# A change to a kernel

A Trainium2 kernel in raw Bass. Each change is traced through the code before it is run; then its result is given, and at the end why.

## The inputs

From the reference program:

~~~python
D_MODEL = 1024
BATCH = 1
SEQ = 512
DEPTH = 1
ATT_PATTERNS = ((128, 1), (512, 4), (2048, 16))
ATT_GROUPS = len(ATT_PATTERNS)
ATT_HEADS = 8
ATT_HEAD_DIM = 64
ATT_WIDTH = ATT_HEADS * ATT_HEAD_DIM
ATT_BLOCK = 128
RWKV_WIDTH = D_MODEL
RWKV_HEAD_DIM = 64
RWKV_HEADS = RWKV_WIDTH // RWKV_HEAD_DIM
DECAY_LORA = 64
AAA_LORA = 64
GATE_LORA = 160
D_FF = 2816
CONV_WIDTH = 3
N_BRANCHES = 2
ATT_IN = ATT_GROUPS * 3 * ATT_WIDTH
RWKV_IN = 3 * RWKV_WIDTH + DECAY_LORA + AAA_LORA + GATE_LORA
GATE_IN = N_BRANCHES * D_MODEL
N_IN = ATT_IN + RWKV_IN + GATE_IN
RMS_EPS = 1e-6
GN_EPS = 64e-5
CHUNK = 64
Q_BLOCK = 128
MLA_HEADS = 8
MLA_NOPE = 64
MLA_ROPE = 32
MLA_QK = MLA_NOPE + MLA_ROPE
MLA_V = 64
Q_LORA = 256
KV_LORA = 128
ROPE_BASE = 10000.0
CA_HEADS = 8
CA_HEAD_DIM = 64
LEFT_CHUNKS = 8
BAND = (LEFT_CHUNKS + 1) * CHUNK
MAX_REL = 256
MLA_WIDTH = MLA_HEADS * MLA_V
CA_WIDTH = CA_HEADS * CA_HEAD_DIM
N_GROUPS = 4
EXPERTS_PER_GROUP = 8
TOP_K = 2
EXPERT_FF = 256
def setup_inputs(seed=0):
    out = dict(first_inputs(seed))
    for name, value in second_inputs(seed + 1).items():
        if name != "x":
            out[name + "_2"] = value
    return out
def setup_inputs(seed=0):
    import zlib
    import numpy as np
    out = dict(_drawn_inputs(seed))
    spreads = {}
    factors = {'norm1_w': 2.967,
     'b_gate': 4.536,
     'w2': 7.34,
     'a0': 4.233,
     'k_k': 4.53,
     'k_a': 3.9,
     'lnx_w': 4.505,
     'lnx_b': 7.19,
     'conv_b': 3.769,
     'g_mix_2': 4.79,
     'g_q_2': 8.0,
     'g_kv_2': 8.0,
     'b_rg_2': 18.691,
     'b_re_2': 17.972,
     'g_final_2': 7.793,
     'g_ffn_2': 5.404}
    for name, (base, spread) in spreads.items():
        noise = np.random.default_rng([zlib.crc32(name.encode()), seed]).standard_normal(out[name].shape)
        drawn = base * np.exp(spread * noise) if base else spread * noise
        out[name] = __import__('jax').numpy.asarray(drawn.astype(out[name].dtype))
    for name, factor in factors.items():
        out[name] = (out[name] * factor).astype(out[name].dtype)
    return out
~~~

## The kernel

This version passes the check below. Parts that the changes do not touch are left out, as marked.

~~~python
from contextlib import ExitStack
import numpy as np
import concourse.bass as bass
from concourse import mybir
F32 = mybir.dt.float32
F32R = mybir.dt.float32r
I32 = mybir.dt.int32
ACT = mybir.ActivationFunctionType
ALU = mybir.AluOpType
AX = mybir.AxisListType
P = 128
T = 512
D = 1024
KT = D // P
R = 4
SLOT = 2048
# ... lines 17 to 23 left out
SLOTS = 64
# ... lines 25 to 94 left out
def job_made(quad, name, part):
    return quad * NJOBS + JOB_AT[name, part] + 1
def job_bank(name, part):
    return 4 + 2 * (JOB_AT[name, part] % 2)
def job_emptied(quad, i):
    engine = JOBS[i][2]
    return engine, quad * PER_QUAD[engine] + sum(who == engine for _, _, who in JOBS[:i + 1])
class Link:
    def __init__(self, eng, sem):
        self.eng, self.sem, self.n, self.off = eng, sem, 0, 0
# ... lines 105 to 110 left out
def build(nc, a, stop=99):
    with ExitStack() as ctx:
# ... lines 113 to 116 left out
        def sem(name):
            return ctx.enter_context(nc.semaphore(name))
# ... lines 119 to 124 left out
        arena = sb("arena", [P, 37888])
        ps = ctx.enter_context(nc.psum_tensor("ps", [P, 8, 512], F32))
        def area(at, *dims):
            n = int(np.prod(dims))
            v = arena[:, at:at + n]
            if len(dims) == 1:
                return v
            if len(dims) == 2:
                return v.rearrange("p (a b) -> p a b", b=dims[1])
            return v.rearrange("p (a b c) -> p a b c", b=dims[1], c=dims[2])
# ... lines 135 to 209 left out
        OB_PIECES = [(OB[:, k, :], OB_HIGH[:, k, :], OB_LOW[:, k, :]) for k in range(4)]
        M2_PIECES = [(merged2[:, k, :], M2_HIGH[:, k, :], M2_LOW[:, k, :]) for k in range(KT)]
        PIECE_AT = {"OA": 0, "H3": 4, "OB": 12, "M2": 16}
        def out_weight(i):
            m = FIRST["mla_out"] + 4 + i
            size = SLOT // 2 if i < 4 or (i < 12 and i % 2 == 1) else SLOT
            high = OUT_W_HIGH[i % 2 + (2 if i >= 4 else 0)]
            return m, high[:, 0:size], ring[:, m % R, 0:size], W_LOW[:, m % R, 0:size]
        H4_HIGH, H4_LOW = [rounded("h4_" + n, offset_of["arena"] + at * 4, KT, T) for n, at in (("high", 6656), ("low", 10752))]
        IN2_W_HIGH = [rounded(f"in2_w_high_{i}", offset_of["arena"] + at * 4, SLOT)[:, :] for i, at in enumerate((14848, 28672))]
        def in2_weight(i):
            m = FIRST["in2"] + i
            size = SLOT // 2 if i == 2 else SLOT
            return m, IN2_W_HIGH[i % 2][:, 0:size], ring[:, m % R, 0:size], W_LOW[:, m % R, 0:size]
        H2T = area(4096, 4, D)
        H2_HIGH = rounded("h2_high", offset_of["hT"], 4, D)
        H2_LOW = rounded("h2_low", offset_of["arena"] + 4096 * 4, 4, D)
        PICKS = rounded("picks", offset_of["arena"] + 10240 * 4, 2, 4, 2 * SLOTS)
        XE = area(8192, 2, 8, 2 * SLOTS)
        SG, MH, MHT = area(11264, 256), area(11520, 256), area(11776, 2, 2 * SLOTS)
        YO = area(12288, 2, D)
        WR, BRT = area(12288, KT, 36), area(12576, 36)
        RL, LOGITS = area(12672, 4, 36), area(8192, T)
        rt_ = [area(12832 + 160 * i, 160) for i in range(12)]
        C2S = small[:, 88:96]
        mod2 = small[:, 96:144]
        rt_e = area(14880, 20)
        MCON = area(14912, 224)
        BEF, SLOT_NO, ROWS = MCON[:, 0:128], MCON[:, 128:192], MCON[:, 192:224]
        SEL, F1, F2 = [area(15136 + 128 * i_, 4, 32) for i_ in range(3)]
        RK, RM = area(15520, 4, 32), area(15648, 4, 34)
        NRD, SINK = area(15844, 4), area(15848, 12)
        IDX = area(15796, 8).bitcast(mybir.dt.uint32)
        WGT, ROW0, RANK2, RANK_IN, WGT_IN = [area(15804 + 8 * i_, 8) for i_ in range(5)]
        GY, GX = area(16384, 8, D), area(24576, 4, D)
        EXPERT_W = [ring[:, (FIRST["moe"] + i) % R, :] for i in range(R)] + [area(28672 + i * SLOT, SLOT) for i in range(2)]
        SECOND_W = [area(at + i * SLOT, SLOT) for at, count in ((16384, 4), (32768, 2)) for i in range(count)]
        EPSC, GNC, ZERO, ONE, ZSINK = [small[:, i:i + 1] for i in range(5)]
        NM, DEN = [small[:, at:at + 4].rearrange("p (a b) -> p a b", b=2) for at in (6, 10)]
        RD = small[:, 14:16]
        PK = small[:, 144:160].rearrange("p (a b c) -> p a b c", b=2, c=4)
        OMU, OKA, GAIN = small[:, 20:47], small[:, 48:56], small[:, 56:64]
        PLS = [small[:, 64:72], small[:, 72:80]]
        ZERO8 = small[:, 80:88]
        RSTD = sb("rstd", [P, T])[:, :]
        full = [sem(f"full{i}") for i in range(R)]
        half_done = sem("half_done")
        freed = {"A": sem("freed_by_act"), "D": sem("freed_by_dve")}
        act_link, dve_link, pool_link = sem("act_link"), sem("dve_link"), sem("pool_link")
        got_const, got_x, got_lora, got_g2, got_masks, got_x1 = [sem(n) for n in (
            "got_const", "got_x", "got_lora", "got_g2", "got_masks", "got_x1")]
        squared, summed, rooted, normed = sem("squared"), sem("summed"), sem("rooted"), sem("normed")
        first_full = [sem(f"first_block_loaded_{i}") for i in range(8 - FIRST_ON_PE)]
        first_summed, first_columned, first_scaled = sem("first_summed"), sem("first_columns_made"), sem("first_scaled")
        consts_made, columned = sem("consts_made"), sem("columns_made")
        ada_full, ada_used = [sem("ada_even_loaded"), sem("ada_odd_loaded")], sem("ada_used")
        scaled = sem("scaled")
        logged = sem("logarithm_made")
        lora_ready = sem("lora_ready")
        made = sem("made")
        emptA, emptD = sem("emptied_by_act"), sem("emptied_by_dve")
        chan, cum, decay, maskp = sem("chan_ready"), sem("cum_ready"), sem("decay_ready"), sem("masked_by_pool")
        stepped, state_ready = sem("stepped"), sem("state_ready")
        y_made, mean_made, var_made, g_made = sem("y_made"), sem("mean_made"), sem("var_made"), sem("g_made")
        y_added, centred, y_sq, y_root, y_final = [sem(n) for n in (
            "y_added", "centred", "y_squared", "y_rooted", "y_final")]
        wo_high, wo_low, merged_high, merged_low = [sem(n) for n in (
            "w_o_high_made", "w_o_low_made", "merged_high_made", "merged_low_made")]
        out_w_high, out_w_low, piece_high, piece_low = [sem(n) for n in (
            "out_weights_high", "out_weights_low", "piece_high_made", "piece_low_made")]
        in2_w_high, in2_w_low, h4_high = [sem(n) for n in ("in2_weights_high", "in2_weights_low", "h4_high_made")]
        gate_ready, lat_gate = sem("gate_ready"), sem("latent_gate_ready")
        scored, masked, peaked, probbed, turned, turnedS, weighed, outed, diag_made = [sem(n) for n in (
            "scored", "masked", "peaked", "probbed", "turned", "turned_copied", "weighed", "outed", "diagonal_made")]
        squares_added = sem("squares_added")
        ADDED_AT = {1: 0, 2: KT - 1, 4: 2 * (KT - 1)}
        norm_scaled, norm_applied = sem("norm_scaled"), sem("norm_applied")
        SCALED_AT, APPLIED_AT = {1: 0, 3: 8, 4: 16}, {1: 0, 2: 8, 3: 16, 4: 24}
        h_high, w_high, w_low = [sem(n) for n in ("h_high_made", "weights_high_made", "weights_low_made")]
        h1_high, h1_low, w_split, w1_high = [sem(n) for n in ("h1_high_made", "h1_low_made", "weights_split", "weights_cast")]
        convd, silud, hidd = sem("conv_scaled"), sem("silu_ready"), sem("hidden_ready")
        silu_c, got_bias, got_pos, got_router = sem("silu_c"), sem("got_bias"), sem("got_positions"), sem("got_router")
        bias_row, bias_out = sem("bias_row"), sem("bias_out")
        lat_sq, lat_sum, lat_root, lat_ready = [sem("latent_" + n) for n in ("squared", "summed", "rooted", "ready")]
        angled, rotated, band_ready = sem("angled"), sem("sines"), sem("band_ready")
        h2_high, h2_low = sem("h2_high_made"), sem("h2_low_made")
        logits_copied, logits_turned = sem("logits_copied"), sem("logits_turned")
        routed, route_exp, h2_made, h2_ready, selected, ranked, counted, rounds_ready, indexed = [sem(n) for n in (
            "logits_made", "route_exp", "h2_made", "h2_ready", "selected", "ranked", "counted", "rounds_ready", "indexed")]
        gu_done, down_made, placed, gathered, xe_ready, silu_m, mhid = [sem(n) for n in (
            "gate_up_done", "down_made", "placed", "gathered", "tokens_ready", "moe_silu", "moe_hidden")]
        expert_full = [sem("expert_" + n) for n in ("gate_even", "gate_odd", "up_even", "up_odd", "down_even", "down_odd")]
        second_full = [sem("second_" + n) for n in ("gate_even", "gate_odd", "up_even", "up_odd", "down_even", "down_odd")]
        hid_turned, hid_ready = sem("moe_hidden_turned"), sem("moe_hidden_ready")
# ... lines 304 to 309 stand in the diff
        out_scaled = sem("out_scaled")
        stored = sem("stored")
        HALVES = {"lora": (0, 3), "rkv": (0, 24), "rw_out": (8, 8), "qk": (12, 12), "v": (6, 6),
                  "at_gate": (8, 0), "at_out": (0, 8), "w_o": (0, 8), "up": (0, 44), "down": (0, 8),
                  "in2": (9, 8), "lat2": (14, 14), "mla_out": (8, 8), "band_out": (8, 8),
                  "w_out2": (0, 8), "moe": (0, 8)}
        BEFORE, na, nd = {}, 0, 0
        for ph, _k in PHASES:
            BEFORE[ph] = {"A": na, "D": nd}
            x_, y_ = HALVES.get(ph, (0, 0))
            na, nd = na + x_, nd + y_
        def full_value(m):
            up0, up1 = FIRST["up"], FIRST["up"] + 22
            ups = sum(1 for x in range(up0, min(m, up1 - 1) + 1) if x % R == m % R)
            return 16 * (m // R + 1 + ups)
        def drain_psum(pe, phase):
            for e in "AD":
                if BEFORE[phase][e]:
                    pe.wait_ge(freed[e], BEFORE[phase][e])
        def bc(v, n):
            return v.unsqueeze(2).broadcast_to([v.shape[0], v.shape[1], n])
        def rep(v, n):
            return v.unsqueeze(1).broadcast_to([v.shape[0], n, v.shape[1]])
        def chunks(v):
            return v.rearrange("p (c k) -> p c k", k=C)
        def chunks2(v):
            return v.rearrange("p s (c k) -> p s c k", k=C)
        def rep2(v):
# ... lines 338 to 343 left out
        def parts1(pair, i):
            qt, hp = pair
# ... lines 346 to 361 left out
        def parts_mla(pair, i):
            qt, hp = pair
# ... lines 364 to 368 left out
        def parts_band(pair, i):
            qt, hp = pair
# ... lines 371 to 382 left out
        def _(sp):
            for src, dst in ((a["consts"][:, 0:CONST_AT["near"][0]], const[:]), (a["cols"], cols[:])):
                sp.dma_start(dst, src).then_inc(got_const, 16)
            xv = a["x"].rearrange("(k p) t -> p k t", p=P)
            n = [0]
            def load(src, parts=P):
                m = n[0]
                n[0] += 1
                if m >= R:
                    sp.wait_ge(half_done, 2 * (m - R) + 2)
                size = src.shape[1] * src.shape[2]
                dst = ring[0:parts, m % R, 0:size].rearrange("p (k c) -> p k c", c=src.shape[2])
                sp.dma_start(dst, src).then_inc(full[m % R], 16)
            def wcols(w, c0, nc_=256):
                return w.rearrange("(k p) c -> p k c", p=P)[:, :, c0:c0 + nc_]
            def load_summed(i):
                sp.dma_start(FIRST_W[i], wcols(a["w_ada"], (FIRST_ON_PE + i) * 256)).then_inc(first_full[i], 16)
# ... lines 400 to 402 left out
            sp.dma_start(x_in, xv).then_inc(got_x, 16)
            for i in range(FIRST_ON_PE, len(FIRST_W)):
                load_summed(i)
            sp.dma_start(W2A2[0:64, :], a["w2"]).then_inc(got_lora, 16)
            sp.dma_start(W2A2[64:128, :], a["a2"]).then_inc(got_lora, 16)
            def load_ada(step):
                for i in ADA_STEPS[step]:
                    if i >= 2:
                        sp.wait_ge(ada_used, i - 1)
                    name, j = ("w_ada", 8 + i // 2) if i < 32 else ("w_ada_2", (i - 32) // 2)
                    rows = a[name].rearrange("(k p) c -> p k c", p=P)[:, i % 2 * 4:i % 2 * 4 + 4]
                    sp.dma_start(ADA_TILE[i % 2], rows[:, :, j * 256:j * 256 + 256]).then_inc(ada_full[i % 2], 16)
# ... lines 415 to 426 left out
            sp.wait_ge(made, 4 * NJOBS)
            sp.wait_ge(emptD, 4 * PER_QUAD["D"])
            sp.wait_ge(emptA, 4 * PER_QUAD["A"])
            sp.dma_start(G2[:, 0, :], a["g2"][0:128, :]).then_inc(got_g2, 16)
            sp.dma_start(G2[0:32, 1, :], a["g2"][128:160, :]).then_inc(got_g2, 16)
# ... lines 432 to 439 left out
            for i, c0 in enumerate(AFTER):
                load_ada(20 + i)
                load(wcols(a["w_in"], c0))
                if i == 3:
                    sp.wait_ge(half_done, 2 * FIRST["qk"])
                    sp.dma_start(masks, a["consts"][:, CONST_AT["near"][0]:CONST_AT["near"][0] + 1792]).then_inc(got_masks, 16)
# ... lines 446 to 449 left out
            for g in range(4):
                load(wcols(a["w_o"], g * 256))
                if g == 0:
                    sp.wait_ge(scored, SCORED[len(pairs)])
                    sp.dma_start(xT, xv).then_inc(got_x1, 16)
            upv = a["w_up"].rearrange("(k p) (g c) -> p g k c", p=P, g=2)
            first = n[0]
            def up_load(m, j):
                for g in range(2):
                    dst = ring[:, m % R, :].rearrange("p (g k c) -> p g k c", g=2, c=P)[:, g]
                    sp.dma_start(dst, upv[:, g, :, j]).then_inc(full[m % R], 8 * 2)
            with sp.Fori(0, 5) as i:
                for j in range(R):
                    m = first + j
                    sp.wait_ge(half_done, i * (2 * R) + (2 * (m - R) + 2))
                    up_load(m, bass.ds(i * (R * P) + j * P, P))
            for j in range(20, 22):
                m = first + j
                sp.wait_ge(half_done, 2 * (m - R) + 2)
                up_load(m, bass.ds(j * P, P))
# ... lines 470 to 485 left out
            for c in range(2):
                load(wcols(a["w_uv_2"], c * 256))
            for g in range(4):
                load(wcols(a["w_in_2"], 1952 + g * 256))
            for g in range(4):
                load(wcols(a["w_oa_2"], g * 256))
            for g in range(4):
                load(wcols(a["w_in_2"], 1952 + D + g * 256))
                load(wcols(a["w_ob_2"], g * 256))
            for g in range(4):
                load(wcols(a["w_out_2"], g * 256))
            if stop < 6:
                return
            gv = a["w_gate_2"].rearrange("e (p k) f -> p e k f", p=P)
            uv = a["w_up_2"].rearrange("e (p k) f -> p e k f", p=P)
            wd = a["w_down_2"].rearrange("e (k p) d -> p e k d", p=P)
            PARTS = ((0, gv, 256), (1, uv, 256), (2, wd, D))
            def expert_load(dst, w, c_, expert, signal):
                sp.dma_start(dst.rearrange("p (k c) -> p k c", c=c_),
                             w[:, expert].rearrange("p e k c -> p (e k) c")).then_inc(signal, 16)
            for part, w, c_ in PARTS:
                for e in range(2):
                    sp.wait_ge(half_done, 2 * (n[0] - R) + 2 * min(2 * part + e, R - 1) + 2)
                    expert_load(EXPERT_W[2 * part + e], w, c_, bass.ds(e, 1), expert_full[2 * part + e])
            for part, w, c_ in PARTS:
                for e in range(2):
                    expert_load(SECOND_W[2 * part + e], w, c_, bass.ds(2 + e, 1), second_full[2 * part + e])
            for part, w, c_ in PARTS:
                sp.wait_ge(*((gu_done, 3), (gu_done, 4), (down_made, 2))[part])
# ... lines 515 to 533 stand in the diff
                sp.dma_start(outv[:, k:k + 2], hT[:, k:k + 2]).then_inc(stored, 16)
            sp.wait_ge(stored, 16 * 4)
        @block.tensor
        def _(pe):
            n = [0]
            def slot():
                m = n[0]
                n[0] += 1
                pe.wait_ge(full[m % R], full_value(m))
                return m
            def half(m, hf, bank, rhs, width=P, kts=KT, out=None, start=True, stop=True, inc=1, cols_=256, slot_=None):
                w = ring[:, m % R, 0:kts * cols_].rearrange("p (k c) -> p k c", c=cols_)
                dst = ps[0:width, bank, :] if out is None else out
                for k in range(kts):
                    mm = pe.matmul(dst, w[:, k, hf * P:hf * P + width], rhs(k),
                                   start=(start and k == 0), stop=(stop and k == kts - 1))
                mm.then_inc(half_done, inc)
            def wait_bank(phase, hh, who):
                cnt = who(hh)
                if cnt:
                    pe.wait_ge(freed[cnt[0]], cnt[1])
            pe.wait_ge(got_const, 32)
            def norm_sum(k_norm, first=0, last=KT):
                for k in range(first, last):
                    pe.wait_ge(squared, KT * k_norm + k + 1)
                    mm = pe.matmul(ps[:, 6, :], ones, hT[:, k, :], start=(k == 0), stop=(k == KT - 1))
                if last == KT:
                    mm.then_inc(summed, 1)
            def norm_total(k_norm):
# ... lines 563 to 1110 left out
            rounds = pe.value_load(NRD[0:1, 0:1].bitcast(I32), min_val=1, max_val=T // SLOTS)
# ... lines 1112 to 1123 left out
            def expert_pair(pair, j, weights, full_, loaded):
                pe.wait_ge(xe_ready, pair * 2 + 2)
                for part in range(2):
                    for k in range(KT):
                        for e in range(2):
                            if k == 0:
                                pe.wait_ge(full_[2 * part + e], loaded)
                            w = weights[2 * part + e].rearrange("p (k c) -> p k c", c=256)
                            mm = pe.matmul(ps[e * SLOTS:(e + 1) * SLOTS, 2 + part, 0:256],
                                           XE[:, j, k, e * SLOTS:(e + 1) * SLOTS], w[:, k, :],
                                           start=(k == 0), stop=(k == KT - 1))
                    mm.then_inc(gu_done, 1)
                gather(pair * 2 + 4, 1 - j, 0)
                gather(pair * 2 + 4, 1 - j, 1)
                pe.wait_ge(mhid, pair + 1)
                for f in range(2):
                    mm = pe.transpose(ps[:, 6, f * P:f * P + P], MH[:, f * P:f * P + P], ident)
                mm.then_inc(hid_turned, 1)
                pe.wait_ge(hid_ready, pair + 1)
                pe.wait_ge(copied["A"], pair + 1)
                pe.wait_ge(copied["D"], pair + 1)
                for e in range(2):
                    pe.wait_ge(full_[4 + e], loaded)
                for c in range(2):
                    for f in range(2):
                        for e in range(2):
                            w = weights[4 + e].rearrange("p (k c) -> p k c", c=D)
                            mm = pe.matmul(ps[e * SLOTS:(e + 1) * SLOTS, 4 + c, :], MHT[:, f, e * SLOTS:(e + 1) * SLOTS],
                                           w[:, f, c * 512:c * 512 + 512], start=(f == 0), stop=(f == 1))
                mm.then_inc(down_made, 1)
# ... lines 1154 to 1163 stand in the diff
                        mm.then_inc(mix_turned, 1)
            pe.wait_ge(freed["D"], BEFORE["moe"]["D"] + 1)
            norm_sum(5)
        @block.scalar
        def _(act):
            lg = Link(act, logged)
            act.wait_ge(got_const, 32)
            def norm_square(k, ready, value):
                act.wait_ge(ready, value)
                act.activation(hT[:, k, :], xT[:, k, :], ACT.Square).then_inc(squared, 1)
            def norm_apply(k_norm, gains, shifts):
                for k in range(KT):
                    act.wait_ge(norm_scaled, SCALED_AT[k_norm] + k + 1)
                    act.activation(hT[:, k, :], hT[:, k, :], ACT.Identity, scale=gains[:, k:k + 1],
                                   bias=shifts[:, k:k + 1]).then_inc(norm_applied, 1)
            def norm_root(k_norm):
                act.preload_act_table_set("natural_log_exp_and_others")
                act.wait_ge(summed, k_norm + 1)
                lg.done(act.activation(RSTD, ps[:, 6, :], ACT.Ln, scale=1.0 / D, bias=EPSC))
                act.activation(RSTD, RSTD, ACT.Exp, scale=-0.5, bias=ZERO).then_inc(rooted, 1)
            act.wait_ge(consts_made, 1)
            act.wait_ge(got_x, 16)
            for k in range(KT):
                act.activation(hT[:, k, :], x_in[:, k, :], ACT.Square).then_inc(squared, 1)
            norm_root(0)
            for k in range(KT):
                act.wait_ge(first_scaled, k + 1)
                act.activation(hT[:, k, :], hT[:, k, :], ACT.Identity, bias=mod[:, k:k + 1]).then_inc(normed, 1)
# ... lines 1192 to 1194 left out
            for i, (dst, rows) in enumerate(((LOW, P), (GLO, P), (GLO2, 32))):
                act.wait_ge(half_done, 2 * FIRST["lora"] + (1, 2, 4)[i])
                act.activation(dst[0:rows], ps[0:rows, i, :], ACT.Identity,
                               scale=OMU[0:rows, 24 + i:25 + i], bias=ZERO[0:rows]).then_inc(scaled, 1)
# ... lines 1199 to 1204 left out
            act.activation(ZSINK, ZERO, ACT.Copy).then_inc(lora_ready, 1)
# ... lines 1206 to 1214 left out
            for q in range(4):
# ... lines 1216 to 1225 left out
                def scale_own(i):
# ... lines 1227 to 1229 left out
                    act.activation(tmp[hf][part], ps[:, (q * 6 + i) % 4, :], ACT.Identity,
                                   scale=OMU[:, o:o + 1], bias=ZERO).then_inc(scaled, 1)
# ... lines 1232 to 1241 left out
                for s in range(2):
                    act.wait_ge(emptD, job_emptied(q, JOB_AT["ssq", s])[1])
                    lg.done(act.activation(tmp[s][10], tmp[s][10], ACT.Ln, bias=ZERO))
                    act.activation(tmp[s][10], tmp[s][10], ACT.Exp, scale=-0.5, bias=ZERO).then_inc(decay, 1)
# ... lines 1246 to 1266 left out
            def y_roots(j):
# ... lines 1268 to 1272 left out
                act.activation(rs, rs, ACT.Exp, scale=-0.5, bias=ZERO).then_inc(y_root, 1)
# ... lines 1274 to 1331 left out
            def out_weight_high(i):
                if i >= 16:
                    return
                m, high, full_, _ = out_weight(i)
# ... lines 1336 to 1338 left out
                act.activation(high, full_, ACT.Copy).then_inc(out_w_high, 1)
# ... lines 1340 to 1432 left out
            def up_col(tap, g, jj, cb):
                base = (COL_AT["conv_w"] + tap * 44 if tap < 3 else COL_AT["conv_b"]) + g * FT
                i = cb(jj)
                return cols[:, base + i:base + i + 1] if isinstance(i, int) else cols[:, bass.ds(i + base, 1)]
# ... lines 1437 to 1462 left out
            def in2_weight_high(i):
                if i >= 9:
                    return
                m, high, full_, _ = in2_weight(i)
# ... lines 1467 to 1469 left out
                act.activation(high, full_, ACT.Copy).then_inc(in2_w_high, 1)
# ... lines 1471 to 1483 left out
            act.activation(ANG[:, 0:2, :], ANG[:, 0:2, :], ACT.Sin, bias=ZERO).then_inc(rotated, 1)
# ... lines 1485 to 1504 left out
            act.activation(LRT, LRT, ACT.Exp, scale=-0.5, bias=ZERO).then_inc(lat_root, 2)
# ... lines 1506 to 1516 left out
            for g in range(4):
                for i in range(2 * g, 2 * g + 2):
                    act.activation(LAT_GATE[i], LAT_GATE[i], ACT.Sigmoid, bias=ZERO).then_inc(lat_gate, 1)
# ... lines 1520 to 1525 left out
            for g in range(4):
                for hf in range(2):
# ... lines 1528 to 1533 left out
                    act.activation(gate2[:, i % 2, :], ps[:, i % 2, :], ACT.Sigmoid, bias=ZERO).then_inc(freed["A"], 1)
# ... lines 1535 to 1557 left out
                for tt in range(4):
                    act.activation(H2_HIGH[:, tt, hf * 512:hf * 512 + 512], H2T[:, tt, hf * 512:hf * 512 + 512],
                                   ACT.Copy).then_inc(h2_high, 1)
            act.activation(SINK[:, 0:1], ZERO, ACT.Copy).then_inc(copied["A"], 1)
            for b in range(2):
                act.activation(SINK[:, 2 + b:3 + b], ZERO, ACT.Copy).then_inc(y_stored[b], 16)
            act.wait_ge(rounds_ready, 1)
            rounds = act.value_load(NRD[0:1, 0:1].bitcast(I32), min_val=1, max_val=T // SLOTS)
            ybuf = a["y_scratch"].rearrange("(e t) d -> t e d", t=2 * SLOTS)
            def tokens(value, par, hf):
                act.wait_ge(gathered, value)
                act.activation(XE[:, par, 4 * hf:4 * hf + 4].rearrange("p k s -> p (k s)"), ps[:, hf, :],
                               ACT.Copy).then_inc(xe_ready, 1)
            tokens(1, 0, 0)
            tokens(2, 0, 1)
            with act.Fori(0, rounds) as r:
                with act.Fori(0, 8) as i:
                    for j in range(2):
                        pair = r * 16 + i * 2 + j
                        act.wait_ge(gu_done, pair * 2 + 3)
                        act.activation(SG, ps[:, 2, 0:256], ACT.Silu).then_inc(silu_m, 1)
                        tokens(pair * 2 + 3, 1 - j, 0)
                        tokens(pair * 2 + 4, 1 - j, 1)
                        act.wait_ge(down_made, pair + 2)
                        act.wait_ge(y_stored[j], r * 128 + i * 16 + 16)
                        act.activation(YO[:, j, 0:512], ps[:, 4, :], ACT.Copy).then_inc(copied["A"], 1)
                        act.wait_ge(copied["A"], pair + 2)
                        act.wait_ge(copied["D"], pair + 2)
# ... lines 1586 to 1592 stand in the diff
        @block.gpsimd
        def _(pool):
            if stop < 1:
                return
            for q in range(4):
                for li, b in enumerate(LEVELS):
                    for g in range(2):
                        if li == 0:
                            pool.wait_ge(made, job_made(q, "akT", g))
                            pool.wait_ge(emptD, job_emptied(q, JOB_AT["abT", g])[1])
                        elif li == 1:
                            pool.wait_ge(made, job_made(q, "rkT", g))
                        else:
                            pool.wait_ge(made, job_made(q, f"y{LEVELS[li - 2]}", g))
                        pool.tensor_tensor(chunks2(work(6 if li % 2 == 0 else 8, g)), chunks2(work(5, g)),
                                           rep2(cst(f"level{b}")), ALU.mult).then_inc(maskp, 1)
            def weights_low(j, value):
                pool.wait_ge(w_high, value)
                slot_ = (FIRST["up"] + j) % R
                pool.tensor_tensor(W_LOW[:, slot_, :], ring[:, slot_, :], W_HIGH[:, j % 2, :].bitcast(F32), ALU.subtract).then_inc(w_low, 1)
            for j in range(2):
                weights_low(j, j + 1)
            with pool.Fori(0, 5) as i:
                for j in range(2, 2 + R):
                    weights_low(j, i * R + (j + 1))
            for d in range(12):
                slot_, size = (FIRST["down"] + d) % R, (2048, 2048, 1536)[d % 3]
                pool.wait_ge(w_high, 22 + d + 1)
# ... lines 1621 to 1634 left out
            pool.dma_start(BT, bass.AP(a["bias_scratch"].tensor, 127, [[639, P], [P * 640, 8], [1, T]])).then_inc(got_bias, 16)
# ... lines 1636 to 1644 left out
            rounds = pool.value_load(NRD[0:1, 0:1].bitcast(I32), min_val=1, max_val=T // SLOTS)
            with pool.Fori(0, rounds) as r:
# ... lines 1647 to 1649 left out
                pool.tensor_tensor(SINK[:, 10:11], ZERO, ZERO, ALU.add).then_inc(round_held, 1)
                for tt in range(4):
                    for w in range(2):
                        pool.indirect_dma_start(GY[:, 2 * tt + w, :], None, a["y_scratch"],
                                                bass.IndirectOffsetOnAxis(ap=IDX[:, 2 * tt + w:2 * tt + w + 1], axis=0)).then_inc(fetched[tt], 16)
                pool.wait_ge(round_held, r + 1)
        @block.vector
        def _(dve):
            lk = Link(dve, dve_link)
            tt, ts, stt = dve.tensor_tensor, dve.tensor_scalar, dve.scalar_tensor_tensor
            lk(dve.memset(EPSC, EPS))
            lk(dve.memset(GNC, GN_EPS))
            dve.memset(ZERO, 0.0).then_inc(dve_link, 1)
# ... lines 1663 to 1665 left out
            lk.done(ts(OMU, col("mu", 0, 27), -1.0, 1.0, ALU.mult, ALU.add))
            ts(OKA, col("k_a", 0, 8), -1.0, 1.0, ALU.mult, ALU.add).then_inc(consts_made, 1)
            def add_rows(j, w, c, first):
                if first and j >= 5:
                    dve.wait_ge(columned, j - 4)
                for k in range(len(c)):
                    if first and k == 0:
                        ins = ts(ACC[:, j % 5, :], w[:, 0, :], c[0], None, ALU.mult)
# ... lines 1674 to 1686 left out
            def gain(m, which, w):
                lk.done(ts(GAIN, m[:, which * 24 + 8:which * 24 + 16], 1.0, None, ALU.add))
# ... lines 1689 to 1693 left out
            for i, w in enumerate(FIRST_W):
                dve.wait_ge(first_full[i], 16)
                lk.done(ts(FIRST_SUM[:, i, :], w[:, 0, :], col("c", 0), None, ALU.mult))
# ... lines 1697 to 1734 left out
            for q in range(4):
# ... lines 1736 to 1745 left out
                for s in range(2):
# ... lines 1747 to 1749 left out
                    lk.done(ts(t_[9], t_[1], col("k_k", 2 * q + s), None, ALU.mult))
                    tt(t_[10], t_[9], t_[9], ALU.mult).then_inc(chan, 1)
                for s in range(2):
                    made_wait(q, "ssq", s)
                    ts(tmp[s][10], ps[:, job_bank("ssq", s), :], 1e-24, None, ALU.max).then_inc(emptD, 1)
                    add_previous(2 + s)
                for s in range(2):
# ... lines 1757 to 1760 left out
                    lk.done(ts(t_[10], t_[4], col("k_a", j), OKA[:, j:j + 1], ALU.mult, ALU.add))
# ... lines 1762 to 1869 left out
            def out_weight_low(i):
                if i >= 16:
                    return
                _, high, full_, low = out_weight(i)
                dve.wait_ge(out_w_high, i + 1)
                tt(low, full_, high.bitcast(F32), ALU.subtract).then_inc(out_w_low, 1)
# ... lines 1876 to 1880 left out
            def attend(u0, parts_of, prob, OT, split_beside=False):
                def peaks(i):
# ... lines 1883 to 1896 left out
                    ts(NM[:, i % 2, :], peak, -pt["scale"], None, ALU.mult).then_inc(peaked, 1)
# ... lines 1898 to 1972 left out
            def up_slot(jj, cb, lbase):
# ... lines 1974 to 1985 left out
                high, low = ((HID_HIGH[:, i, :], HID_LOW[0][:, i, :]) if isinstance(i, int) else
                             [v.rearrange("p a t -> p (a t)") for v in (HID_HIGH[:, bass.ds(i, 1), :], HID_LOW[1][:, bass.ds(i - 2, 1), :])])
# ... lines 1988 to 1992 left out
            def up_col(tap, g, jj, cb):
                base = COL_AT["conv_w"] + tap * 44 + g * FT
                i = cb(jj)
                return cols[:, base + i:base + i + 1] if isinstance(i, int) else cols[:, bass.ds(i + base, 1)]
# ... lines 1997 to 2010 left out
            def in2_weight_low(i):
                _, high, full_, low = in2_weight(i)
                dve.wait_ge(in2_w_high, i + 1)
                tt(low, full_, high.bitcast(F32), ALU.subtract).then_inc(in2_w_low, 1)
# ... lines 2015 to 2031 left out
            lk.done(ts(ANG[:, 2, :], ANG[:, 2, :], cst("freq"), None, ALU.mult))
            for i_, quarter in enumerate((0.0, 0.25)):
                o_, tr = ANG[:, i_, :], ANG[:, 3, :]
                lk.done(ts(tr, ANG[:, 2, :], 1.0 / (2 * np.pi), quarter, ALU.mult, ALU.add))
                lk.done(ts(tr, tr, ROUND, -ROUND, ALU.add, ALU.add))
# ... lines 2037 to 2039 left out
                lk.done(ts(o_, o_, quarter * 2 * np.pi, PI_, ALU.add, ALU.min))
                ins = ts(o_, o_, -PI_, None, ALU.max)
# ... lines 2042 to 2046 left out
            lk.done(ts(SIN, ANG[:, 0, :], cst("rotsign"), None, ALU.mult))
# ... lines 2048 to 2087 left out
            ts(ONE, ZERO, 1.0, None, ALU.add).then_inc(band_ready, 1)
# ... lines 2089 to 2138 left out
            for tt_ in range(4):
                lk.done(tt(WIDE[:, tt_], LE[:, tt_].rearrange("p (g e) -> p g e", e=8), bc(OG[:, tt_], 8), ALU.mult))
            for tt_ in range(4):
                red(ES[:, tt_], WIDE[:, tt_].rearrange("p g e -> p e g"), ALU.add)
# ... lines 2143 to 2153 left out
            lk.done(ts(W1, ex[:, :, 4], 1.0, None, ALU.add))
            lk.done(tt(W1, W1, GS, ALU.mult))
            lk.done(dve.reciprocal(W1, W1))
            lk.done(tt(W2, W1, ex[:, :, 4], ALU.mult))
            for tt_ in range(4):
                lk.done(dve.tensor_copy(WGT[:, 2 * tt_:2 * tt_ + 1], W1[:, tt_:tt_ + 1]))
                lk.done(dve.tensor_copy(WGT[:, 2 * tt_ + 1:2 * tt_ + 2], W2[:, tt_:tt_ + 1]))
            for F_, O_ in ((F1, O1), (F2, O2)):
                for tt_ in range(4):
                    lk.done(tt(F_[:, tt_].rearrange("p (g e) -> p g e", e=8), bc(OG[:, tt_], 8), rep(O_[:, tt_], 4), ALU.mult))
            tt(SEL, F1, F2, ALU.add).then_inc(selected, 1)
            def low_tokens(hf):
                for tt_ in range(4):
                    dve.wait_ge(h2_high, 4 * hf + tt_ + 1)
                    tt(H2_LOW[:, tt_, hf * 512:hf * 512 + 512], H2T[:, tt_, hf * 512:hf * 512 + 512],
                       H2_HIGH[:, tt_, hf * 512:hf * 512 + 512].bitcast(F32), ALU.subtract).then_inc(h2_low, 1)
            low_tokens(0)
            dve.wait_ge(ranked, 1)
            dve.wait_ge(counted, 1)
            lk.done(dve.tensor_copy(RK, ps[:, 6, 0:128].rearrange("p (t e) -> p t e", e=32)))
            lk.done(dve.tensor_reduce(NRD[:, 1:2], ps[:, 3, 0:32], AX.X, ALU.max))
            lk.done(ts(NRD[:, 1:2], NRD[:, 1:2], 1.0 / SLOTS, (SLOTS - 1.0) / SLOTS - 0.5 + 0.5 / SLOTS, ALU.mult, ALU.add))
            lk.done(ts(NRD[:, 1:2], NRD[:, 1:2], ROUND, -ROUND, ALU.add, ALU.add))
            dve.tensor_copy(NRD[:, 0:1].bitcast(I32), NRD[:, 1:2]).then_inc(rounds_ready, 1)
            far = 4096.0
            lk.done(stt(RM[:, :, 0:32], SEL, -far, RK, ALU.mult, ALU.add))
            lk.done(ts(RM[:, :, 0:32], RM[:, :, 0:32], far, None, ALU.add))
            lk.done(ts(RM[:, :, 32:34], RM[:, :, 0:2], -float(SLOTS), None, ALU.add))
# ... lines 2182 to 2187 stand in the diff
                   rank_.broadcast_to([P, 4, SLOTS]), ALU.is_equal).then_inc(placed, 1)
            place(0, 0, 0)
            place(1, 0, 1)
            low_tokens(1)
            two = lambda ap: ap.rearrange("p (t w) -> p t w", w=2)
            for w, F_ in enumerate((F1, F2)):
                lk.done(tt(SEL, F_, RK, ALU.mult))
                red(two(RANK2)[:, :, w], SEL, ALU.add)
                lk.done(tt(F_, F_, rep(ROWS, 4), ALU.mult))
                red(two(ROW0)[:, :, w], F_, ALU.add)
            lk.done(dve.memset(GX, 0.0))
            dve.wait_ge(rounds_ready, 1)
            rounds = dve.value_load(NRD[0:1, 0:1].bitcast(I32), min_val=1, max_val=T // SLOTS)
            def mix_second(r, tt_):
                dve.wait_ge(half_mixed, r * 4 + (tt_ + 1))
                stt(GX[:, tt_, :], GY[:, 2 * tt_ + 1, :], WGT_IN[:, 2 * tt_ + 1:2 * tt_ + 2], GX[:, tt_, :],
                    ALU.mult, ALU.add).then_inc(mixed[tt_], 1)
            with dve.Fori(0, rounds) as r:
                ts(RANK_IN, RANK2, 0.0, SLOTS - 1.0, ALU.max, ALU.min).then_inc(round_link, 1)
                dve.wait_ge(round_link, r * 5 + 1)
                tt(IDX, RANK_IN, ROW0, ALU.add).then_inc(indexed, 1)
                tt(WGT_IN, RANK_IN, RANK2, ALU.is_equal).then_inc(round_link, 1)
# ... lines 2210 to 2216 stand in the diff
                        for second in range(2):
                            place(i * 4 + (2 * j + 2 + second), 1 - j, second)
                        dve.wait_ge(gu_done, pair * 2 + 4)
                        dve.wait_ge(silu_m, pair + 1)
                        tt(MH, ps[:, 3, 0:256], SG, ALU.mult).then_inc(mhid, 1)
                        dve.wait_ge(hid_turned, pair + 1)
                        dve.tensor_copy(MHT.rearrange("p f s -> p (f s)"), ps[:, 6, 0:256]).then_inc(hid_ready, 1)
                        dve.wait_ge(down_made, pair + 2)
                        dve.wait_ge(y_stored[j], r * 128 + i * 16 + 16)
                        dve.tensor_copy(YO[:, j, 512:D], ps[:, 5, :]).then_inc(copied["D"], 1)
                dve.wait_ge(placed, r * 32 + 34)
                ts(RM, RM, -float(SLOTS), None, ALU.add).then_inc(round_link, 1)
                dve.wait_ge(round_link, r * 5 + 5)
                for tt_ in range(4):
                    dve.wait_ge(fetched[tt_], r * 32 + 32)
                    stt(GX[:, tt_, :], GY[:, 2 * tt_, :], WGT_IN[:, 2 * tt_:2 * tt_ + 1], GX[:, tt_, :],
                        ALU.mult, ALU.add).then_inc(half_mixed, 1)
                    if tt_ >= 1:
                        mix_second(r, tt_ - 1)
                mix_second(r, 3)
            for k in range(KT):
                dve.wait_ge(mix_turned, k + 1)
                stt(xT[:, k, :], ps[:, MIX_BANK[k], :], mod2[:, 40 + k:41 + k], xT[:, k, :], ALU.mult, ALU.add).then_inc(freed["D"], 1)
            dve.wait_ge(rooted, 6)
            for k in range(KT):
                stt(hT[:, k, :], xT[:, k, :], col("g_final_2", k), RSTD, ALU.mult, ALU.mult).then_inc(out_scaled, 1)
def kernel(**inputs):
    import numpy as _np
# ... lines 2245 to 2289 left out
~~~

## The check

Each version is built for the chip and then run in the instruction-level simulator with its race detector on. The run must end, and the outputs must be finite and agree with the reference within bounds. A version can fail by a data race, a semaphore race, a deadlock, NaN or inf, wrong values, a read of memory that it has not written, or a refusal by the build. The simulator fills memory that was never written with NaN and refuses most reads of bytes that still belong to an earlier tile. The race detector takes semaphore waits and drains, with what follows from them, as order. Queue order serves between TensorE's matmuls and transposes, except in the row-tile case below; on another engine it does not order a compute instruction's write after an earlier compute instruction's read, whatever the distance. It also counts as data races, when nothing orders them, two engines on one PSUM bank and 32-partition quadrant, reads included; two matmuls from different row tiles of one tiling mode into one bank and quadrant; and two Pool instructions in which different Q7 cores both read or both write the same 16 partitions, the cores being counted from each operand's start partition. A wait on an engine's compute instruction covers its earlier compute instructions. Most reads of SBUF or PSUM bytes last written under another tensor's name are refused, padding included.

## Change 1, to the kernel above

~~~diff
--- before.py
+++ after.py
@@ -304,6 +304,7 @@
         copied = {"A": sem("result_by_act"), "D": sem("result_by_dve")}
         y_stored = [sem("results_stored_even"), sem("results_stored_odd")]
         fetched = [sem(f"fetched{i}") for i in range(4)]
+        step_begun = sem("step_begun")
         mixed = [sem(f"mixed_{i}") for i in range(4)]
         MIX_BANK = (6, 0, 1, 2, 3, 4, 5, 7)
         mix_turned, round_link, half_mixed, round_held = [sem(n) for n in ("mix_turned", "round_link", "half_mixed", "round_held")]
@@ -515,19 +516,21 @@
                 for e in range(2):
                     expert_load(EXPERT_W[2 * part + e], w, c_, bass.ds(4 + e, 1), expert_full[2 * part + e])
             for part, w, c_ in PARTS:
-                sp.wait_ge(*((gu_done, 7), (gu_done, 8), (down_made, 4))[part])
+                sp.wait_ge(*((gu_done, 5), (gu_done, 6), (down_made, 3))[part])
                 for e in range(2):
-                    expert_load(EXPERT_W[2 * part + e], w, c_, bass.ds(6 + e, 1), expert_full[2 * part + e])
+                    expert_load(SECOND_W[2 * part + e], w, c_, bass.ds(6 + e, 1), second_full[2 * part + e])
             sp.wait_ge(rounds_ready, 1)
             rounds = sp.value_load(NRD[0:1, 0:1].bitcast(I32), min_val=1, max_val=T // SLOTS)
             with sp.Fori(2, rounds * 8) as q:
                 quad = sp.snap(q % 8, min_val=0, max_val=7)
-                for j in range(2):
+                for j, buffers, full_ in ((0, EXPERT_W, expert_full), (1, SECOND_W, second_full)):
                     pair = q * 2 + j
+                    if j:
+                        sp.wait_ge(step_begun, q + 1)
                     for part, w, c_ in PARTS:
-                        sp.wait_ge(*((gu_done, pair * 2 + 1), (gu_done, pair * 2 + 2), (down_made, pair + 1))[part])
+                        sp.wait_ge(*((gu_done, pair * 2 - 1), (gu_done, pair * 2), (down_made, pair))[part])
                         for e in range(2):
-                            expert_load(EXPERT_W[2 * part + e], w, c_, bass.ds(quad * 4 + (2 * j + e), 1), expert_full[2 * part + e])
+                            expert_load(buffers[2 * part + e], w, c_, bass.ds(quad * 4 + (2 * j + e), 1), full_[2 * part + e])
             outv = a["out"].rearrange("(k p) t -> p k t", p=P)
             for k in range(0, KT, 2):
                 sp.wait_ge(out_scaled, k + 2)
@@ -1154,10 +1157,10 @@
             expert_pair(0, 0, EXPERT_W, expert_full, 16)
             expert_pair(1, 1, SECOND_W, second_full, 16)
             with pe.Fori(1, rounds * 8) as q:
-                for j in range(2):
-                    expert_pair(q * 2 + j, j, EXPERT_W, expert_full, q * 32 + j * 16)
+                expert_pair(q * 2, 0, EXPERT_W, expert_full, q * 16 + 16)
+                expert_pair(q * 2 + 1, 1, SECOND_W, second_full, q * 16 + 16)
             for tt in range(4):
-                pe.wait_ge(mixed[tt], rounds)
+                pe.wait_ge(mixed[tt], rounds + 1)
                 for k in range(KT):
                     mm = pe.transpose(ps[:, MIX_BANK[k], tt * P:tt * P + P], GX[:, tt, k * P:k * P + P], ident)
                     if tt == 3:
@@ -1586,7 +1589,7 @@
                         act.dma_start(ybuf[:, bass.ds(i * 2 + j, 1), :].rearrange("t e d -> t (e d)"),
                                       YO[:, j, :]).then_inc(y_stored[j], 16)
                 for tt in range(4):
-                    act.wait_ge(mixed[tt], r + 1)
+                    act.wait_ge(mixed[tt], r + 2)
             for k in range(KT):
                 norm_square(k, freed["D"], BEFORE["moe"]["D"] + k + 1)
             norm_root(5)
@@ -2182,6 +2185,8 @@
             ts(SINK[:, 4:5], ZERO, 1.0, None, ALU.add).then_inc(copied["D"], 1)
             ts(SINK[:, 6:7], ZERO, 1.0, None, ALU.add).then_inc(down_made, 1)
             ts(SINK[:, 8:9], ZERO, 1.0, None, ALU.add).then_inc(gu_done, 2)
+            for tt_ in range(4):
+                ts(SINK[:, (1, 3, 5, 7)[tt_]:(2, 4, 6, 8)[tt_]], ZERO, 1.0, None, ALU.add).then_inc(mixed[tt_], 1)
             def place(col_, par, second):
                 rank_ = RM[:, :, col_:col_ + 1] if isinstance(col_, int) else RM[:, :, bass.ds(col_, 1)]
                 tt(PICKS[:, par, :, second * SLOTS:(second + 1) * SLOTS], SLOT_NO.unsqueeze(1).broadcast_to([P, 4, SLOTS]),
@@ -2210,7 +2215,10 @@
                 dve.wait_ge(round_link, r * 5 + 2)
                 tt(WGT_IN, WGT_IN, WGT, ALU.mult).then_inc(round_link, 1)
                 ts(RANK2, RANK2, -float(SLOTS), None, ALU.add).then_inc(round_link, 1)
+                for tt_ in range(4):
+                    dve.wait_ge(mixed[tt_], r + 1)
                 with dve.Fori(0, 8) as i:
+                    ts(SINK[:, 9:10], ZERO, 1.0, None, ALU.add).then_inc(step_begun, 1)
                     for j in range(2):
                         pair = r * 16 + i * 2 + j
                         dve.wait_ge(down_made, pair + 1)
~~~

### Trace

1. The hunks in order.
 - Semaphores: `step_begun` is added.
 - sync engine: experts 6 and 7 go to `SECOND_W`/`second_full` with waits 5, 6, 3. In the `Fori(2, ...)` loop even pairs use `EXPERT_W` and odd pairs use `SECOND_W`, with lower waits and a new `step_begun` wait for `j=1`.
 - tensor engine: the loop alternates buffers with threshold `q*16+16`; the final wait on `mixed` becomes `rounds + 1`.
 - scalar engine: the round-end wait on `mixed` becomes `r + 2`.
 - vector engine, before the loop: four `SINK` writes, in columns 1, 3, 5 and 7, each raise `mixed[tt_]`.
 - vector engine, in the loop: a wait `mixed[tt_] >= r+1` per round, and per step a write of `SINK[:, 9:10]` raising `step_begun`.

2. Values of `gu_done` and `down_made`. The vector engine seeds `gu_done` by 2 and `down_made` by 1. Each pair adds 2 and 1. After pair p, part 0 gives 2p+3, part 1 gives 2p+4, and down gives p+2. Pair 3 overwrites the buffers of pair 1, so the thresholds must be 5, 6, 3, which is what the new line says. In the loop, pair n overwrites pair n-2: 2(n-2)+3 = 2n-1, then 2n, then n. The line `((gu_done, pair * 2 - 1), (gu_done, pair * 2), (down_made, pair))` agrees. For q=2, j=0, pair 4: 7, 8, 4, which mean that pair 2 is done. For q=8, j=1, pair 17: 33, 34, 17, which mean pair 15.

3. Load counts. `expert_full[x]` gets 16 for pair 0, 16 for pair 2, then 16 per q. The tensor engine at q=1 waits 32, at q=2 waits 48, at q=15 waits 256. `second_full` counts the same way for pairs 1, 3, 5. Each reload of one buffer follows the matmuls that waited on the previous count, so two loads of one buffer never mix in the count. This closes.

4. Does `SECOND_W` collide with anything? Its addresses are 16384 to 24576 and 32768 to 36864. `GY = area(16384, 8, D)` is 16384 to 24576, so the gate and up buffers of the odd pairs are `GY`. `GX` runs from 24576 to 28672 and `EXPERT_W[4:6]` from 28672 to 32768, so these do not touch. The question is whether a load for round r+1 can land while round r uses `GY`.
 At q=8, j=1 the sync engine waits `step_begun >= 9`. The first eight counts come from round 0, so the ninth is the first step of round 1. Before that write the vector engine waits `mixed[tt_] >= 2` for all four. The seed is 1 and round 0 adds 1 through `mix_second`, which reads the odd rows of `GY`. The even rows are read by the `half_mixed` instruction that it waits on. All `GY` reads precede the load.

5. The other direction: the gather of round 0 into `GY` against the reads of pair 15. The gather's own waits are in lines 1647 to 1649, which are left out. What is printed is that pair 15's result is stored only after `act.wait_ge(down_made, pair + 2)`, which follows every matmul of pair 15. A gather that waits for those stores is ordered. The printed lines leave no fault to claim here.

6. Can the new wait deadlock? For q=8, even pair 16 is loaded before `step_begun` is awaited. The vector engine reaches round 1 after pair 15, whose weights came at q=7, and after the gather and mix. None of those needs pair 17. In a middle trip, q=4, pair 9 waits for `step_begun` 5, which needs the vector engine through pair 7, loaded at q=3. No cycle appears.

7. `mixed` thresholds. The seed makes round r finish at r+2. The scalar engine waits `r + 2`, the tensor engine `rounds + 1`, and the vector engine's entry wait for round 0 is met by the seed alone. All increments of each `mixed` come from the vector engine. The counting closes.

8. Operands of the new writes. `SINK = area(15848, 12)` covers 15848 to 15860, so columns 1 to 9 are inside it. `ZERO` is set at the start. The shapes are `[P, 1]`, legal on the vector engine. The `SINK[:, 9:10]` write repeats, but between two steps the vector engine waits on `down_made`, which follows the tensor engine's wait on `hid_ready`, a later vector instruction than the write. The repeats are ordered.

9. Who else writes `SINK`? The vector engine has 4, 6 and 8 already. The pool engine writes `SINK[:, 10:11]`. The scalar engine writes `SINK[:, 0:1]`, and then `for b in range(2): act.activation(SINK[:, 2 + b:3 + b], ZERO, ACT.Copy).then_inc(y_stored[b], 16)`. For b=0 that is column 2, for b=1 column 3. The new vector loop uses `(1, 3, 5, 7)[tt_]`, and tt_=1 is `SINK[:, 3:4]`. Two engines write the same four bytes in each partition. Does anything order them?

10. Scalar write first? The vector engine would need a wait on `y_stored[1]` or a later scalar increment. Its printed waits just before the new writes are `h2_high` up to 4 in `low_tokens(0)`, `ranked` and `counted`, and between `RM[:, :, 32:34]` and the `SINK` writes there is no omitted line. `h2_high` 4 covers only the first half of the scalar copies; the second half and the `SINK` writes come later in the scalar stream. `ranked` and `counted` come from tensor engine lines that are left out, but only a wait there on `y_stored[1]` or a later scalar increment would help, and the later ones stand behind `act.wait_ge(rounds_ready, 1)`. The wait on `y_stored[j]` in the vector loop comes far after the new write.

11. Vector write first? The scalar engine would need to wait on `mixed[1]` or a later vector increment before its write. Its `rounds_ready` wait stands after the `SINK` writes, and the `rounds_ready` increment itself precedes the new vector write, so it would not cover it either. Of the later vector increments, the `h2_low` counts of `low_tokens(1)` need the scalar copies of the second half first. No printed wait gives the order. The Trainium skill says that the engines run their own instruction streams in parallel and synchronise only through semaphores, so program position gives none.

12. Columns 1, 5, 7 and 9 have no other writer printed. Nothing reads the values of column 3, so the numbers do not suffer, but both accesses are writes to one SBUF location.

13. Weighing. The weight pipeline, its counts and the `GY` overlap close. The one fault is `SINK[:, 3:4]`, written by the scalar engine for `y_stored[1]` and by the vector engine for `mixed[1]` with no wait between them. It is met before the expert loop and does not depend on the routing or the number of rounds. The forecast is a data race reported on `SINK`.

Verdict before the run: it fails with a data race (chance of passing: 8 in 100).

### Result

The version failed with a data race.

~~~text
RaceCondition: Single-core race (core 0)
WRITE(arena) without proper synchronization with prior op WRITE(arena) which is Activation instruction #852, but this WRITE is only synchronized with Activation instructions through #845.
Prior Instruction I-14744 : ACT Activation out=[dt.float32@arena_set+15851:[[37888, 128], [1, 1]]] in=[dt.float32@small_set+2:[[160, 128], [1, 1]], 0, 1, 0] func=ActivationFunctionType.Copy  update:S[results_stored_odd]+=16
Current Instruction I-18688 : DVE TensorScalarPtr out=[dt.float32@arena_set+15851:[[37888, 128], [1, 1]]] in=[dt.float32@small_set+2:[[160, 128], [1, 1]], 1] op0=AluOpType.add reverse0=False op1=AluOpType.bypass reverse1=False apply_transpose=False is_tensor_scalar_addr=False is_scalar_tensor_tensor=False is_tensor_tensor_scan=False negate_second_output=False  update:S[mixed_1]++1
~~~

## Trying a fix

Steps 9 to 11 found it. Element 15851 of `arena` is `SINK[:, 3:4]`: ACT's write raises `results_stored_odd`, DVE's raises `mixed_1`, and DVE is synchronised only through Activation #845, before #852. The seeds need columns that only DVE writes; 1, 5, 7 and 9 are such.

~~~diff
--- before.py
+++ after.py
@@ -2187,5 +2187,5 @@
             ts(SINK[:, 8:9], ZERO, 1.0, None, ALU.add).then_inc(gu_done, 2)
             for tt_ in range(4):
-                ts(SINK[:, (1, 3, 5, 7)[tt_]:(2, 4, 6, 8)[tt_]], ZERO, 1.0, None, ALU.add).then_inc(mixed[tt_], 1)
+                ts(SINK[:, (1, 5, 7, 9)[tt_]:(2, 6, 8, 10)[tt_]], ZERO, 1.0, None, ALU.add).then_inc(mixed[tt_], 1)
             def place(col_, par, second):
                 rank_ = RM[:, :, col_:col_ + 1] if isinstance(col_, int) else RM[:, :, bass.ds(col_, 1)]
~~~

Column 3 is left to the scalar engine. Column 9 is shared by the seed of `mixed[3]` and the `step_begun` write, both on the vector engine, and the wait `mixed[tt_] >= r + 1` orders the first repeat. All counts stay the same. The remaining risk is a fault behind the first one, chiefly the gather into `GY` against pair 15's weights, whose waits are left out. Chance of passing: 84 in 100.

The patched version passed the check.

The run confirms that the move off column 3 removes the reported race and that no other fault stood behind it in the simulator; the patched version was not run on a chip. It cures the fault and adds no wait, so the change gives up nothing. "1, 5, 7 and 9 are such" holds of the printed lines; for the left-out ones it is likely. The printed lines show no other sink column that two engines write.

## Why change 1 failed

The deciding rule is the check's: accesses by two engines to the same bytes, with a write among them and no wait or drain that orders them, are a race, even if nobody reads the value. Before the change the vector engine's printed sink writes took columns 4, 6 and 8, which kept them apart from the scalar engine's.

On a chip the overlap is real, but no printed line reads column 3 and the semaphores rise either way, so likely only the checker objects (not run).

The trace in hindsight. Steps 9 and 10 decided it. From the `h2_high` limit of 4 the scalar stream holds four second-half copies and three sink writes, seven instructions, which fits #845 against #852. Step 11 holds for the `h2_low` counts of the second half: no line stands between the scalar copies that they need and the sink writes. A scalar wait on another vector increment, such as `placed`, could only stand in left-out lines, and the message confirms that the writes are unordered. Steps 5 and 10 leaned on left-out lines, for the gather's own waits and for `ranked` and `counted`. The message shows that synchronisation reached only #845, which settles the second. The patched version passes with the same buffer alternation, weight counts and `step_begun`, which supports steps 2 to 8 in the simulator; what steps 4 and 6 say of round 1 is exercised only if the run had a second round, and the number of rounds is not printed.

To carry over. When a change adds dummy writes that only raise semaphores, compare their scratch columns with those of every other engine, expanding expressions such as `2 + b`, and look for a wait between equal ones even if nobody reads the value.
